# A change to a kernel

A Trainium2 kernel in Tile. Each change is traced through the code before it is run; then its result is given, and at the end why.

## The inputs

From the reference program:

~~~python
D_MODEL = 1024
BATCH = 1
SEQ = 512
DEPTH = 2
HEAD_DIM = 64
HG_HEADS = 4
HG_WIDTH = HG_HEADS * HEAD_DIM
HG_CHUNK = 64
ATT_HEADS = 8
ATT_KV_HEADS = 2
ATT_WIDTH = ATT_HEADS * HEAD_DIM
ATT_KV_WIDTH = ATT_KV_HEADS * HEAD_DIM
WINDOW = 128
ROPE_THETA = 10000.0
SG_GROUPS = 4
SG_WIDTH = SG_GROUPS * HEAD_DIM
SG_CHUNK = 128
MIX_WIDTH = HG_WIDTH + ATT_WIDTH + SG_WIDTH
IN_SPLITS = (HG_WIDTH, HG_WIDTH, HG_WIDTH, HG_WIDTH,
             ATT_WIDTH, ATT_KV_WIDTH, ATT_KV_WIDTH,
             SG_WIDTH, SG_WIDTH)
IN_WIDTH = sum(IN_SPLITS)
D_FF = 2816
PLE_DIM = 256
N_NORMS = 8
EPS = 1e-6
MASK_VALUE = -1e30
LB_FLOOR = 1e-30
kernel_name = "hybrid_hgrn2_swa_sink_sgu_macaron"
_drawn_inputs = setup_inputs
def setup_inputs(seed: int = 0) -> dict:
    key = jax.random.key(seed)
    ks = jax.random.split(key, 20)
    def nrm(k, shape, scale):
        return jax.random.normal(k, shape, jnp.float32) * scale
    x = nrm(ks[0], (BATCH, SEQ, D_MODEL), 1.0)
    p = nrm(ks[1], (DEPTH, BATCH, SEQ, PLE_DIM), 1.0)
    positions = (jnp.arange(SEQ, dtype=jnp.int32)[None, :]
                 + jax.random.randint(ks[2], (BATCH, 1), 0, 1024, dtype=jnp.int32))
    return {
        "x": x,
        "p": p,
        "positions": positions,
        "norm_gains": 1.0 + nrm(ks[3], (DEPTH, N_NORMS, D_MODEL), 0.05),
        "w_in": nrm(ks[4], (DEPTH, D_MODEL, IN_WIDTH), D_MODEL ** -0.5),
        "w_out": nrm(ks[5], (DEPTH, MIX_WIDTH, D_MODEL), MIX_WIDTH ** -0.5),
        "ffn1_gate_up": nrm(ks[6], (DEPTH, D_MODEL, 2 * D_FF), D_MODEL ** -0.5),
        "ffn1_down": nrm(ks[7], (DEPTH, D_FF, D_MODEL), D_FF ** -0.5),
        "ffn2_gate_up": nrm(ks[8], (DEPTH, D_MODEL, 2 * D_FF), D_MODEL ** -0.5),
        "ffn2_down": nrm(ks[9], (DEPTH, D_FF, D_MODEL), D_FF ** -0.5),
        "hgrn_lb_logits": nrm(ks[10], (DEPTH, HG_WIDTH), 0.5),
        "hgrn_norm_gain": 1.0 + nrm(ks[11], (DEPTH, HEAD_DIM), 0.05),
        "attn_sinks": nrm(ks[12], (DEPTH, ATT_HEADS), 0.5),
        "sg_ln_gain": 1.0 + nrm(ks[13], (DEPTH, SG_WIDTH), 0.05),
        "sg_spatial_w": nrm(ks[14], (DEPTH, SG_GROUPS, SG_CHUNK, SG_CHUNK), SG_CHUNK ** -0.5),
        "sg_spatial_b": 1.0 + nrm(ks[15], (DEPTH, SG_GROUPS, SG_CHUNK), 0.1),
        "ple_proj": nrm(ks[16], (DEPTH, PLE_DIM, D_MODEL), PLE_DIM ** -0.5),
        "ple_gate": nrm(ks[17], (DEPTH, D_MODEL, D_MODEL), D_MODEL ** -0.5),
    }
def setup_inputs(seed=0):
    import zlib
    import numpy as np
    out = dict(_drawn_inputs(seed))
    spreads = {}
    factors = {'attn_sinks': 7.766, 'sg_ln_gain': 3.297, 'hgrn_norm_gain': 3.585}
    for name, (base, spread) in spreads.items():
        noise = np.random.default_rng([zlib.crc32(name.encode()), seed]).standard_normal(out[name].shape)
        drawn = base * np.exp(spread * noise) if base else spread * noise
        out[name] = __import__('jax').numpy.asarray(drawn.astype(out[name].dtype))
    for name, factor in factors.items():
        out[name] = (out[name] * factor).astype(out[name].dtype)
    return out
~~~

## The kernel

This version passes the check below. Parts that the changes do not touch are left out, as marked.

~~~python
import math
from contextlib import ExitStack, contextmanager
from functools import partial
import numpy as np
import concourse.bass as bass
import concourse.tile as tile
from concourse import mybir
from concourse._compat import with_exitstack
F32 = mybir.dt.float32
F32R = mybir.dt.float32r
I32 = mybir.dt.int32
U8 = mybir.dt.uint8
BF16 = mybir.dt.bfloat16
AF = mybir.ActivationFunctionType
ALU = mybir.AluOpType
AX = mybir.AxisListType
PSUM = bass.MemoryType.PSUM
P = 128
D = 1024
S = 512
NT = S // P
KD = D // P
DFF = 2816
KF = DFF // P
EPS = 1e-6
NLEV = 7
TINY = 1e-30
CUT = 2.0 ** -60
ALL = slice(None)
def shape_constants():
# ... lines 31 to 37 left out
    for lv in range(NLEV):
# ... lines 39 to 45 left out
        second = tt[(tt // s) % 2 == 1]
        for i, t in enumerate(second):
            base = t // (2 * s) * 2 * s
            lmask[base:base + s, lv, i] = 1
# ... lines 50 to 63 left out
def kernel_body(ctx: ExitStack, tc: tile.TileContext, a: dict, out: bass.AP, phases=None):
    nc = tc.nc
    seq = phases or [(l, f) for l in range(2) for f in ("ffn1", "mix", "ffn2", "ple")]
    const = ctx.enter_context(tc.tile_pool(name="const", bufs=1))
    dpool = ctx.enter_context(tc.tile_pool(name="dpool", bufs=1, space=bass.MemoryType.DRAM))
    hT_pool = ctx.enter_context(tc.tile_pool(name="hT", bufs=5))
    wpool = ctx.enter_context(tc.tile_pool(name="w", bufs=5))
    small = ctx.enter_context(tc.tile_pool(name="small", bufs=8))
    psum = ctx.enter_context(tc.tile_pool(name="psum", bufs=2, space=PSUM))
    bpool = ctx.enter_context(tc.tile_pool(name="boundary", bufs=1))
    upool = ctx.enter_context(tc.tile_pool(name="tiles", bufs=1))
    U_BUFS = {"r": 5, "h": 8}
    PHASE = {"ffn": {"u": (4, 1024), "s": (4, 1024), "x": (4, 1024), "z": (5, 1024)},
# ... lines 77 to 79 left out
    def open_phase(kind):
        cur.update(kind=kind, pool=tc.alloc_tile_pool(name=f"{kind}{len(cur)}", reuse_waits="tile"))
    def close_phase():
        cur["pool"].release()
    def ctile(name, shape, dt=F32, bufs=1):
        return const.tile(shape, dt, tag=name, name=name, bufs=bufs)
    PS_BUFS = {"pg": 2, "pm": 4, "pt": 2}
    def ps(name, tag):
        return psum.tile([P, 512], F32, tag=tag, name=name, bufs=PS_BUFS[tag])
    def ut(name, tag, dt=F32):
        if tag in U_BUFS:
            return upool.tile([P, 512], dt, tag=tag, name=name, bufs=U_BUFS[tag])
        n, w = PHASE[cur["kind"]][tag]
        return cur["pool"].tile([P, w], dt, tag=tag, name=name, bufs=n)
    def bt(name):
        return ut(name, "r")
    def sm(name, w=1, tag="n"):
        return small.tile([P, 8], F32, tag="sm" + tag, name=name)[:, :w]
    def load_const(name, src, shape=None, dt=F32):
        t = ctile(name, shape or list(src.shape), dt)
        nc.sync.dma_start(t[:], src)
        return t
    HN = [slice(0, 512), slice(512, 1024)]
    def tsl(t):
        return slice(t * P, (t + 1) * P)
    ident = load_const("ident", a["c_ident"])
    h = [[ut("h", "h") for _ in range(2)] for _ in range(NT)]
    mhalf = ctile("mhalf", [P, 8])
    nc.vector.memset(mhalf[:], -0.5)
    WST = 2
    newest = {}
    def split_lo(out_, in_, hi, eng=nc.vector):
        newest["lo"] = eng.tensor_tensor(out=out_, in0=in_, in1=hi.bitcast(F32), op=ALU.subtract)
    def cast_hi(out_, in_):
        newest["hi"] = nc.scalar.copy(out_, in_)
    @contextmanager
    def behind(marks):
        with ExitStack() as st:
            for x in marks or ():
                st.enter_context(tc.issue_after(x.ins))
            yield
    def marks():
        return newest["hi"], newest["lo"]
    def w_pair():
        return tuple(wpool.tile([P, 1024], F32R, tag=x, name=x) for x in ("whi", "wlo"))
    def load_w(view, k=None, utag=None, eng=nc.vector):
        st = wpool.tile([P, 1024], F32, tag="wst", name="wst", bufs=WST)
        nc.sync.dma_start(st[:].rearrange("p (a b) -> p a b", a=k) if k else st[:], view)
        if isinstance(utag, list):
            hi, lo = utag
        elif utag and PHASE[cur["kind"]][utag][1] == 1024:
            hi, lo = ut("uwh", utag, F32R), ut("uwl", utag, F32R)
        elif utag:
            his = [ut("uwh", utag, F32R) for _ in range(2)]
            los = [ut("uwl", utag, F32R) for _ in range(2)]
            for n in range(2):
                cast_hi(his[n][:], st[:, n * 512:(n + 1) * 512])
                split_lo(los[n][:], st[:, n * 512:(n + 1) * 512], his[n][:], eng)
            return lambda c, w=512: (his[c // 512][:, c % 512:c % 512 + w], los[c // 512][:, c % 512:c % 512 + w])
        else:
            hi, lo = w_pair()
        cast_hi(hi[:], st[:])
        split_lo(lo[:], st[:], hi[:], eng)
        return lambda c, w=512: (hi[:, c:c + w], lo[:, c:c + w])
    def pow_mhalf(v, w=1, tag="n"):
        r = sm("r", w, tag)
        nc.gpsimd.tensor_tensor(out=r, in0=v, in1=mhalf[:, :w], op=ALU.pow)
        return r
    def load_gain(l, i):
        g = []
        for n in range(2):
            g.append(bpool.tile([P, 512], F32, tag="gain", name=f"gain{l}{i}{n}", bufs=4))
            tc.keep_in_program_order(nc.sync.dma_start(g[n][:], a["norm_gains"][l, i:i + 1, HN[n]].to_broadcast([P, 512])))
        return g
    def post_tile(t, parts, g, scale):
        sums = sm("ssq", 2)
        tmp = [bt("tmp") for _ in range(2)]
        v = sm("v")
        for n in range(2):
            nc.scalar.activation(tmp[n][:], parts[n], AF.Square, scale=1.0 / 32, accum_out=sums[:, n:n + 1])
            if n:
                nc.vector.tensor_scalar(out=v, in0=sums[:, 0:1], scalar1=sums[:, 1:2], scalar2=EPS, op0=ALU.add, op1=ALU.add)
            nc.vector.scalar_tensor_tensor(out=tmp[n][:], in0=parts[n], scalar=scale, in1=g[n][:],
                                           op0=ALU.mult, op1=ALU.mult)
        r = pow_mhalf(v)
        for n in range(2):
            nc.vector.scalar_tensor_tensor(out=h[t][n][:], in0=tmp[n][:], scalar=r, in1=h[t][n][:],
                                     op0=ALU.mult, op1=ALU.add)
    def big(name):
        return hT_pool.tile([P, 4, S], F32R, tag="hT", name=name)
    def new_hT(name, by_tile):
        return by_tile, [big(f"{name}{i}") for i in range(4)]
    def hT_cut(hT, q, t):
        by_tile, x = hT
        if by_tile:
            return x[t][:, q, :].rearrange("p (j s) -> p j s", j=4), x[t][:, 2 + q, :].rearrange("p (j s) -> p j s", j=4)
        return x[q][:, :, tsl(t)], x[2 + q][:, :, tsl(t)]
    def pre_tile(t, g, hT, tag="pt", later=False):
        ss = sm("ss", 2)
        hn = [bt("hn") for _ in range(2)]
        for n in range(2):
            newest["sq"] = nc.scalar.activation(hn[n][:], h[t][n][:], AF.Square, scale=1.0 / 32, accum_out=ss[:, n:n + 1])
        v = sm("v")
        nc.vector.tensor_scalar(out=v, in0=ss[:, 0:1], scalar1=ss[:, 1:2], scalar2=EPS, op0=ALU.add, op1=ALU.add)
        r = pow_mhalf(v)
        for n in range(2):
            newest["hn"] = nc.vector.scalar_tensor_tensor(out=hn[n][:], in0=h[t][n][:], scalar=r, in1=g[n][:], op0=ALU.mult, op1=ALU.mult)
        def turn(tag=tag, pin=lambda x: x):
            for q in range(2):
                pt = ps("ptr", tag)
                for j in range(4):
                    pin(nc.tensor.transpose(pt[:, j * P:(j + 1) * P], hn[q][:, j * P:(j + 1) * P], ident[:]))
                p3 = pt[:].rearrange("p (j s) -> p j s", j=4)
                hi, lo = hT_cut(hT, q, t)
                nc.scalar.copy(hi, p3)
                nc.vector.tensor_tensor(out=lo, in0=p3, in1=hi.bitcast(F32), op=ALU.subtract)
        if later:
            return turn
        turn()
    def split_ps(pt, name, tag):
        hi, lo = tag if isinstance(tag, list) else (ut(name + "h", tag, F32R), ut(name + "l", tag, F32R))
        nc.scalar.copy(hi[:], pt)
        nc.vector.tensor_tensor(out=lo[:], in0=pt, in1=hi[:].bitcast(F32), op=ALU.subtract)
        return hi, lo
    def mm3(acc, lhs, rhs, first, last, pin=lambda x: x):
        (lh, ll), (rh, rl) = lhs, rhs
        pin(nc.tensor.matmul(acc, lh, rh, start=first, stop=False))
        pin(nc.tensor.matmul(acc, lh, rl, start=False, stop=False))
        pin(nc.tensor.matmul(acc, ll, rh, start=False, stop=last))
    def mm1(acc, lhs, rhs, x, first, last):
        nc.tensor.matmul(acc, lhs[x == 2], rhs[x == 1], start=first, stop=last)
    def cut(pair, sl):
        return pair[0][:, sl], pair[1][:, sl]
    def hT_k(hT, k, tok):
        by_tile, x = hT
        if by_tile:
            t, c = tok.start // P, slice(k % 4 * P, (k % 4 + 1) * P)
            return x[t][:, k // 4, c], x[t][:, 2 + k // 4, c]
        return x[k // 4][:, k % 4, tok], x[2 + k // 4][:, k % 4, tok]
    def in_order(ins):
        return tc.keep_in_program_order(ins)
    TAIL, TURN = 4, {4: 0, 6: 1}
    chains, turns = [], {}
    def turn(t, **kw):
        if t in turns:
            turns.pop(t)(**kw)
    FT = [0, 2]
    HALVES = [slice(0, 256), slice(256, 512)]
    def ffn(l, w_gu, w_down, i, ends, hook):
        def w_view(mp, gu, q):
            c0 = gu * DFF + mp * 256
            return w_gu[q * 512:(q + 1) * 512, c0:c0 + 256].rearrange("(k p) c -> p k c", p=P)
        def four(x):
            return x[:].rearrange("p (a b) -> p a b", a=4)
        open_phase("ffn")
        S = {x: [ut(f"S{x}{y}", "s" if x < 3 else "x", F32R) for y in "hl"] for x in (1, 2, 3, 4)}
        raw1 = [ut("wraw", "z") for _ in range(4)]
        first = [(ut("uwh", "u", F32R), ut("uwl", "u", F32R)) for _ in range(2)]
        w = {}
        for gu in range(2):
            for q in range(2):
                st = wpool.tile([P, 1024], F32, tag="wst", name="wst", bufs=WST)
                tc.keep_in_program_order(nc.sync.dma_start(four(st), w_view(0, gu, q)))
                hi, lo = first[q] if gu == 0 else w_pair()
                cast_hi(hi[:], st[:])
                split_lo(lo[:], st[:], hi[:], nc.gpsimd if gu == q == 0 and i == 0 else nc.vector)
                w[gu, q] = hi, lo
                if q and not gu:
                    yield marks()
        yield
        hT = hTs[i]
        turn(0)
        turn(1)
        def whole(half, q, staged=True):
            x = wpool.tile([P, 1024], F32, tag="wst", name="A32", bufs=WST) if staged else ut("A32", "z")
            hi, lo = (hT[1][y][:, :, HALVES[half]].bitcast(F32) for y in (q, 2 + q))
            nc.vector.tensor_tensor(out=four(x), in0=hi, in1=lo, op=ALU.add)
            return x
        def make(n, x, y, op, out):
            nc.vector.tensor_tensor(out=out[:], in0=x[:], in1=y[:], op=op)
            nc.scalar.copy(S[n][0][:], out[:])
        def low(n, x):
            split_lo(S[n][1][:], x[:], S[n][0][:])
        raws = {}
        def load_raw(mp):
            raws[mp] = raw1 if mp == 1 else [ut("wraw", "z" if mp % 2 else "u") for _ in range(4)] if mp < NMP else []
            for j, x in enumerate(raws[mp]):
                pin(nc.sync.dma_start(four(x), w_view(mp, j % 2, j // 2)))
        def split(x):
            hi, lo = w_pair()
            nc.scalar.copy(hi[:], x[:])
            split_lo(lo[:], x[:], hi[:])
            return hi, lo
        def sub(out, x, y):
            nc.vector.tensor_tensor(out=out[:], in0=x[:], in1=y[:], op=ALU.subtract)
        def operands(mp):
            b11, b12, b21, b22 = raws[mp]
            load_raw(mp + 1)
            yield split(b11)
            yield split(b21)
            sub(b11, b12, b11)
            yield split(b11)
            sub(b11, b22, b11)
            sub(b21, b21, b11)
            yield split(b11)
            sub(b12, b22, b12)
            yield split(b22)
            yield split(b12)
            yield split(b21)
        def moving(kind):
            if kind in S:
                hi, lo = S[kind]
                return lambda k: (hi[:, k * 256:(k + 1) * 256], lo[:, k * 256:(k + 1) * 256])
            half, q = kind
            tok = HALVES[half]
            return lambda k: (hT[1][q][:, k, tok], hT[1][2 + q][:, k, tok])
        A11, A12, A22 = (0, 0), (0, 1), (1, 1)
        MS = [("M1", A11), ("M2", A12), ("M5", 1), ("M6", 2), ("M3", 4), ("M7", 3), ("M4", A22)]
        NMP = KF // 2
        gd = [dpool.tile([P, 1024], F32, tag=f"gd{m}", name=f"gd{m}", bufs=2) for m in range(NMP)]
        def pin(ins):
            return tc.keep_in_program_order(ins)
        def product(acc, w, kind, fresh):
            mv = moving(kind)
            for m in range(2):
                for k in range(4):
                    (wh, wl), (ah, al) = w, mv(k)
                    c = slice(k * 256 + m * P, k * 256 + m * P + P)
                    for n, (x, y) in enumerate([(wh, ah), (wh, al), (wl, ah)]):
                        pin(nc.tensor.matmul(acc[:, m * 256:(m + 1) * 256], x[:, c], y, start=fresh and m == k == n == 0,
                                             stop=m == 1 and k == 3 and n == 2, skip_group_check=True))
        def stream():
            for mp in range(2, NMP):
                for (name, kind), w in zip(MS, operands(mp)):
                    yield mp, name, kind, w
        ahead, queue = stream(), []
        def prefetch(n=1):
            for _ in range(n):
                x = next(ahead, None)
                if x:
                    queue.append(x)
        def plain(acc, w, m, gu, tok):
            mms = [(k, x) for x in range(3) for k in range(KD)]
            for k, x in mms:
                hi, lo = w[gu, k // 4]
                c = slice((k % 4) * 256 + m * P, (k % 4) * 256 + m * P + P)
                pin(nc.tensor.matmul(acc[m, gu][:, tok], (hi if x < 2 else lo)[:, c], hT_k(hT, k, tok)[x == 1],
                                     start=(k, x) == mms[0], stop=(k, x) == mms[-1]))
        def store(mp, G):
            pin(nc.sync.dma_start(gd[mp][:], G[:]))
        acc = {(m, gu): ps(f"gu{m}{gu}", ("pg", "pm")[m]) for m in range(2) for gu in range(2)}
        def plain_out(m):
            sg = ut("sg", "r")
            nc.scalar.activation(sg[:], acc[m, 0][:], AF.Silu)
            nc.vector.tensor_tensor(out=sg[:], in0=acc[m, 1][:], in1=sg[:], op=ALU.mult)
            pin(nc.sync.dma_start(gd[0][:, m * 512:(m + 1) * 512], sg[:]))
        LOOK = 4
        st_ = {}
        def m2(x):
            return x[:].rearrange("p (m s) -> p m s", m=2)
        def g_half(G, half):
            return G[:].rearrange("p (m s) -> p m s", m=2)[:, :, HALVES[half]]
        def step(mp, name, kind, w):
            d = st_.setdefault(mp, {})
            if name in ("M1", "M2", "M5"):
                b = {"M1": "X", "M2": "Y", "M5": "Z"}[name]
                d[b] = ps(b, ("pg", "pt")[mp % 2] if b == "X" else "pm")
            bank = {"M2": "Y", "M5": "Z", "M3": "Z"}.get(name, "X")
            product(d[bank][:], w, kind, name in ("M1", "M2", "M5"))
            X, Y, Z = (d.get(x) for x in "XYZ")
            add = nc.vector.tensor_tensor
            if name == "M2":
                d["c11"] = ut("c11", "r")
                nc.scalar.copy(d["c11"][:], X[:])
                add(out=d["c11"][:], in0=Y[:], in1=d["c11"][:], op=ALU.add)
                nc.scalar.activation(d["c11"][:], d["c11"][:], AF.Silu)
            if name == "M5":
                d["c22"] = ut("c22", "r")
                nc.scalar.copy(d["c22"][:], Z[:])
            if name == "M6":
                d["c12"] = ut("c12", "r")
                nc.scalar.copy(d["c12"][:], X[:])
            if name == "M3":
                d["G"] = ut("g", "z") if mp > NMP - 3 else wpool.tile([P, 1024], F32, tag="wst", name="g", bufs=WST)
                add(out=d["c12"][:], in0=Z[:], in1=d["c12"][:], op=ALU.add)
                add(out=g_half(d["G"], 0), in0=m2(d["c12"]), in1=m2(d["c11"]), op=ALU.mult)
            if name == "M7":
                add(out=d["c22"][:], in0=X[:], in1=d["c22"][:], op=ALU.add)
            if name == "M4":
                sg = ut("sg", "r")
                nc.scalar.activation(sg[:], X[:], AF.Silu)
                add(out=g_half(d["G"], 1), in0=m2(sg), in1=m2(d["c22"]), op=ALU.mult)
                store(mp, d["G"])
        def mp1(name, w):
            step(1, name, dict(MS)[name], w)
        load_raw(1)
        b11, b12, b21, b22 = raws[1]
        with tc.manual_schedule(engines={mybir.EngineType.Activation, mybir.EngineType.DVE}):
            w1 = split(b11)
            w2 = split(b21)
            for gu in range(2):
                for m in range(2):
                    plain(acc, w, m, gu, HALVES[0])
                    if 2 * gu + m in FT:
                        turn(2 + FT.index(2 * gu + m), pin=pin)
            a21, a22 = whole(1, 0), whole(1, 1)
            make(1, a21, a22, ALU.add, a22)
            sub(b11, b12, b11)
            low(1, a22)
            w5 = split(b11)
            for gu in range(2):
                plain(acc, w, 0, gu, HALVES[1])
            plain_out(0)
            a11 = whole(0, 0, False)
            make(3, a11, a21, ALU.subtract, a21)
            make(2, a22, a11, ALU.subtract, a11)
            sub(b11, b22, b11)
            low(2, a11)
            for gu in range(2):
                plain(acc, w, 1, gu, HALVES[1])
            plain_out(1)
            load_raw(2)
            w6 = split(b11)
            mp1("M1", w1)
            sub(b21, b21, b11)
            a12 = whole(0, 1)
            make(4, a12, a11, ALU.subtract, a12)
            mp1("M2", w2)
            sub(b12, b22, b12)
            low(4, a12)
            w3 = split(b22)
            mp1("M5", w5)
            low(3, a21)
            w7 = split(b12)
            mp1("M6", w6)
            w4 = split(b21)
        prefetch(1)
        mp1("M3", w3)
        prefetch(1)
        mp1("M7", w7)
        held = (1, "M4", A22, w4)
        while True:
            prefetch(LOOK - len(queue))
            if not queue:
                break
            x = queue.pop(0)
            if x[:2] == (5, "M2"):
                hook(0)
            if x[1] == "M4" and x[0] < NMP - 1:
                held = x
                continue
            if x[1] == "M4":
                step(*held)
            step(*x)
            if x[1] == "M2" and x[0] < NMP - 1:
                step(*held)
        ORD = {0: "pt", 1: "pg", 2: "pm", 3: "pm"}
        accs = {}
        ws, gs = {}, {}
        def down(t, k):
            for n in range(2):
                if not k:
                    accs[t, n] = ps(f"acc{t}{n}", ORD[t])
                mm3(accs[t, n][:], cut(gs[k], tsl(t)), ws[k](n * 512), k == 0, False)
        for k in range(KF):
            if k == 4:
                gpost, npre = ends()
            if k == 6:
                hook(1)
            ws[k] = load_w(w_down[k * P:(k + 1) * P, :])
            if k % 2 == 0:
                gl, gh = ut("gl", "z", F32R), ut("gh", "z", F32R)
                nc.sync.dma_start(gl[:].bitcast(F32), gd[k // 2][:])
                nc.scalar.copy(gh[:], gl[:].bitcast(F32))
                nc.vector.tensor_tensor(out=gl[:], in0=gl[:].bitcast(F32), in1=gh[:].bitcast(F32), op=ALU.subtract)
            gs[k] = tuple(x[:, (k % 2) * 512:(k % 2 + 1) * 512] for x in (gh, gl))
            if k < KF - TAIL:
                for t in range(NT):
                    down(t, k)
        def parts(t):
            return [accs[t, n][:] for n in range(2)]
        for t in range(NT):
            tail = [(n, k) for n in range(2) for k in range(KF - TAIL, KF)]
            if t == NT - 1:
                early(i + 1)
                for e in range(2):
                    post_tile(e, parts(e), gpost, 0.5)
                    turns[e] = npre(e, later=True)
                tail.sort(key=lambda x: x[1])
            for u, (n, k) in enumerate(tail):
                mm3(accs[t, n][:], cut(gs[k], tsl(t)), ws[k](n * 512), False, k == KF - 1, pin)
                if t == NT - 1 and u in TURN and (u == 4 or seq[i + 1][1] == "mix"):
                    with behind(() if TURN[u] else (newest["sq"], newest["hn"])):
                        turn(TURN[u], tag=("pg", "pt")[TURN[u]], pin=pin)
        for t in (2, 3):
            chains.append((t, parts(t), gpost, 0.5, npre))
        close_phase()
    def mix_w(l, j):
        return a["w_in"][l][j * 256:(j + 1) * 256, 1792:].rearrange("(k p) c -> p k c", p=P), 2
    def ple_w(l, k):
        return a["ple_gate"][l, k * P:(k + 1) * P, :], None
    got = {}
    def early(i):
        l, f = seq[i]
        view = mix_w if f == "mix" else ple_w
        got[i] = []
        if f == "mix":
            x = big("w0")
            got[i].append(load_w(*view(l, 0), [x[:, y:y + 2, :].rearrange("p a b -> p (a b)") for y in (0, 2)]))
        got[i].append(load_w(*view(l, len(got[i]))))
    def ple(l, i, ends):
        open_phase("ple")
# ... lines 492 to 494 left out
        for j in range(2):
            nc.sync.dma_start(raw[j][:].rearrange("p (t c) -> p t c", t=2),
                              a["p"][l, 0, j * 256:(j + 1) * 256, :].rearrange("(t p) c -> p t c", p=P))
        wg = got[i]
        for k in range(1, KD):
            wg.append(load_w(*ple_w(l, k), (held["b"], held["c"][:2], held["c"][2:])[k - 1] if k < 4 else None))
            if k == 4:
                wp = [load_w(a["ple_proj"][l, x * P:(x + 1) * P, :], utag="a") for x in range(2)]
# ... lines 503 to 507 left out
        PT = [8, 2]
        pT = []
        def turn_p():
            for k in range(2):
                pt = ps("ppT", "pt")
                for t in range(NT):
                    nc.tensor.transpose(pt[:, tsl(t)], raw[t // 2][:, (t % 2) * 256 + k * P:(t % 2) * 256 + (k + 1) * P], ident[:])
                pT.append(split_ps(pt[:], "pT", held["q"][2 * k:2 * k + 2]))
        def embed(t, pj):
            for n in range(2):
                for k in range(2):
                    mm3(pj[n][:], cut(pT[k], tsl(t)), wp[k](n * 512), k == 0, k == 1)
        for t in range(NT):
            pj = [ps("pj", "pm") for n in range(2)]
            gt = [ps("gate", "pg") for n in range(2)]
            if t == NT - 1 and nturns[0]:
                nturns[0]()
            if t:
# ... lines 526 to 532 left out
            turn(t)
            for u, (n, k) in enumerate(steps):
                mm3(gt[n][:], hT_k(hT, k, tsl(t)), wg[k](n * 512), k == ks[0], k == ks[-1])
                if u == PT[0]:
                    turn(t + 1)
                    if not t:
                        turn_p()
                if t == NT - 1 and u == PT[1] and nturns[1]:
                    nturns[1]()
            if not t:
                embed(t, pj)
            if t < NT - 1:
                ys = []
                for n in range(2):
                    y = ut("y", "t") if t else ys0[n]
                    nc.scalar.activation(y[:], gt[n][:], AF.Sigmoid)
                    nc.vector.tensor_tensor(out=y[:], in0=pj[n][:], in1=y[:], op=ALU.mult)
                    ys.append(y[:])
                post_tile(t, ys, gpost, 1.0)
                nturns[t] = npre(t, later=True)
                if t == NT - 2 and nturns[t]:
                    turns[t] = nturns[t]
        def last():
            for n in range(2):
                y = bt("y")
                nc.scalar.activation(y[:], gt[n][:], AF.Sigmoid)
                nc.vector.tensor_tensor(out=pj[n][:], in0=pj[n][:], in1=y[:], op=ALU.mult)
            return [x[:] for x in pj]
        chains.append((NT - 1, last, gpost, 1.0, npre))
        close_phase()
    mixers = any(f == "mix" for _, f in seq)
    C = {}
    def mix_setup():
# ... lines 566 to 568 left out
        lm = ut("lmst", "r")
        nc.sync.dma_start(lm[:, :NLEV * 64], a["c_lmask"])
        nc.vector.tensor_copy(C["lmask"][:], lm[:, :NLEV * 64])
        C["spans"] = ctile("spans", [P, 8 * P], F32R)
        for i in range(2):
            st = ut("spst", "r")
            nc.sync.dma_start(st[:], a["c_spans"][:, i * 512:(i + 1) * 512])
            nc.vector.tensor_copy(C["spans"][:, i * 512:(i + 1) * 512], st[:])
        lb = ctile("lb", [P, 8, 4])
        lg = ctile("lg", [P, 4])
        nc.sync.dma_start(lg[:].rearrange("p (l c) -> p l c", l=2), a["hgrn_lb_logits"].rearrange("l (c p) -> p l c", p=P))
        mx, e, sm_, pr = ctile("lbm", [P, 2]), ctile("lbe", [P, 4]), ctile("lbs", [P, 2]), ctile("lbp", [P, 4])
        nc.vector.tensor_tensor(out=mx[:], in0=lg[:, 0:2], in1=lg[:, 2:4], op=ALU.max)
        for l in range(2):
            nc.vector.tensor_tensor(out=e[:, 2 * l:2 * l + 2], in0=lg[:, 2 * l:2 * l + 2], in1=mx[:], op=ALU.subtract)
        pl = nc.scalar.preload_act_table_set("natural_log_exp_and_others")
        with tc.issue_after(tc.keep_in_program_order(pl).ins):
            nc.scalar.activation(e[:], e[:], AF.Exp)
            nc.vector.tensor_tensor(out=sm_[:], in0=e[:, 0:2], in1=e[:, 2:4], op=ALU.add)
            nc.vector.reciprocal(sm_[:], sm_[:])
            for l in range(2):
                nc.vector.tensor_tensor(out=pr[:, 2 * l:2 * l + 2], in0=e[:, 2 * l:2 * l + 2], in1=sm_[:], op=ALU.mult)
            LB, A_, CC, CA, KD_, OM, T0, T1 = (lb[:, i, :] for i in range(8))
            nc.vector.tensor_tensor(out=LB[:, 0:2], in0=pr[:, 0:2], in1=pr[:, 0:2], op=ALU.subtract)
            nc.vector.tensor_tensor(out=LB[:, 2:4], in0=pr[:, 0:2], in1=pr[:, 2:4], op=ALU.add)
            nc.vector.tensor_tensor(out=LB[:, 2:4], in0=LB[:, 2:4], in1=pr[:, 0:2], op=ALU.subtract)
            nc.vector.tensor_scalar(out=T0, in0=LB, scalar1=TINY, scalar2=None, op0=ALU.max)
            nc.vector.tensor_tensor(out=KD_, in0=T0, in1=LB, op=ALU.subtract)
            nc.vector.tensor_scalar(out=T1, in0=T0, scalar1=1.0 / CUT, scalar2=1.0, op0=ALU.mult, op1=ALU.min)
            nc.vector.tensor_scalar(out=T0, in0=T0, scalar1=CUT, scalar2=None, op0=ALU.max)
            nc.scalar.activation(T0, T0, AF.Ln)
            nc.scalar.activation(T1, T1, AF.Ln)
            nc.vector.tensor_tensor(out=A_, in0=T0, in1=T1, op=ALU.add)
            nc.vector.tensor_scalar(out=OM, in0=LB, scalar1=-1.0, scalar2=1.0, op0=ALU.mult, op1=ALU.add)
            nc.vector.tensor_scalar(out=CC, in0=OM, scalar1=CUT, scalar2=None, op0=ALU.max)
            nc.scalar.activation(CC, CC, AF.Ln)
            nc.vector.tensor_tensor(out=CA, in0=CC, in1=A_, op=ALU.subtract)
        C["lb"] = dict(A=A_, c=CC, cA=CA, kd=KD_, om=OM)
        pi = ut("pi", "r", I32)
        nc.sync.dma_start(pi[:], a["positions"].to_broadcast([P, S]))
        ang = ut("ang", "r")
        nc.vector.tensor_copy(ang[:], pi[:])
# ... lines 611 to 617 left out
        MAGIC = 1.5 * 2 ** 23
        for nm, turn, off in (("sin", 0.0, 0.0), ("cos", 0.25, math.pi / 2)):
            tb = ctile(nm, [P, S])
            n_ = ut("nturn", "r")
            nc.vector.tensor_scalar(out=n_[:], in0=ang[:], scalar1=float(np.float32(1 / (2 * math.pi))), scalar2=turn, op0=ALU.mult, op1=ALU.add)
            nc.vector.tensor_scalar(out=n_[:], in0=n_[:], scalar1=MAGIC, scalar2=None, op0=ALU.add)
            nc.vector.tensor_scalar(out=n_[:], in0=n_[:], scalar1=MAGIC, scalar2=None, op0=ALU.subtract)
            src = ang
            for cst in (C1, C2, C3, C4):
                nc.vector.scalar_tensor_tensor(out=tb[:], in0=n_[:], scalar=-cst, in1=src[:], op0=ALU.mult, op1=ALU.add)
                src = tb
            if off:
                nc.vector.tensor_scalar(out=tb[:], in0=tb[:], scalar1=float(np.float32(off)), scalar2=None, op0=ALU.add)
            nc.vector.tensor_scalar(out=tb[:], in0=tb[:], scalar1=3.1415925, scalar2=-3.1415925, op0=ALU.min, op1=ALU.max)
            C[nm] = tb
        for nm in ("sin", "cos"):
# ... lines 634 to 638 left out
    def mix_params(l):
        d = {}
        d["sink"] = ctile("sink", [P, 8], bufs=2)
        nc.sync.dma_start(d["sink"][:], a["attn_sinks"][l:l + 1, :].to_broadcast([P, 8]))
        d["hgain"] = ctile("hgain", [P, 64], bufs=2)
        nc.sync.dma_start(d["hgain"][:], a["hgrn_norm_gain"][l:l + 1, :].to_broadcast([P, 64]))
        d["lng"] = ctile("lng", [P, 256])
        nc.sync.dma_start(d["lng"][:], a["sg_ln_gain"][l:l + 1, :].to_broadcast([P, 256]))
        d["sgb"] = ctile("sgb", [P, 4], bufs=2)
        nc.sync.dma_start(d["sgb"][:], a["sg_spatial_b"][l].rearrange("g t -> t g"))
        raw = ut("sgw", "r")
        nc.sync.dma_start(raw[:].rearrange("p (g s) -> p g s", g=4), a["sg_spatial_w"][l].rearrange("g t s -> t g s"))
        triu = ut("triu", "r")
        nc.sync.dma_start(triu[:, :P], a["c_triu"])
        pt = ps("wT", "pt")
        for g in range(4):
            nc.tensor.transpose(pt[:, tsl(g)], raw[:, tsl(g)], ident[:])
        d["wT"] = ctile("wT", [P, 512])
        nc.vector.tensor_tensor(out=d["wT"][:].rearrange("p (g s) -> p g s", g=4), in0=pt[:].rearrange("p (g s) -> p g s", g=4),
                                in1=triu[:, :P].unsqueeze(1).to_broadcast([P, 4, P]), op=ALU.mult)
        return d
    def mix(l, i, ends, prms):
        yield from mix_body(l, i, ends, prms)
    def mix_body(l, i_, ends, prms):
        W = a["w_in"][l]
        tt, stt, ts_ = nc.vector.tensor_tensor, nc.vector.scalar_tensor_tensor, nc.vector.tensor_scalar
        act = nc.scalar.activation
        def rows_cols(c0, in_l=0):
            return [load_w(W[j * 256:(j + 1) * 256, c0:c0 + 512].rearrange("(k p) c -> p k c", p=P), 2,
                           "e" if j < in_l else None) for j in range(4)]
        def cols(c0):
            return [load_w(W[q * 512:(q + 1) * 512, c0:c0 + 256].rearrange("(k p) c -> p k c", p=P), 4) for q in range(2)]
        def tok_gemm(w, t, name):
            acc = ps(name, "pg")
            turn(t)
            for k in range(KD):
                if k == 3:
                    turn(t + 1)
                mm3(acc[:], hT_k(hT, k, tsl(t)), w[k // 2]((k % 2) * 512), k == 0, k == KD - 1)
            return acc
        def chan_gemm(w, m, name):
            acc = ps(name, "pg")
            for k in range(KD):
                mm3(acc[:], w[k // 4]((k % 4) * 256 + m * P, P), hT_k(hT, k, ALL), k == 0, k == KD - 1)
            return acc
# ... lines 684 to 704 left out
        def lact(*args, **kw):
            with tc.issue_after(pl.ins):
                act(*args, **kw)
# ... lines 708 to 744 left out
        def gates(i):
            g, e = gt[i], ut("ge", "t")
            lact(e[:], g[:], AF.Abs)
            lact(e[:], e[:], AF.Exp, scale=-1.0)
            lact(e[:], e[:], AF.Ln, bias=1.0)
            stt(out=e[:], in0=g[:], scalar=0.0, in1=e[:], op0=ALU.min, op1=ALU.subtract)
            lact(e[:], e[:], AF.Exp)
            nc.gpsimd.tensor_tensor(out=g[:].rearrange("p (a d) -> p a d", d=64), in0=e[:].rearrange("p (a d) -> p a d", d=64),
                                    in1=prm["hgain"][:].unsqueeze(1).to_broadcast([P, 8, 64]), op=ALU.mult)
        def vtok(n):
            return vt[n // 2][:, (n % 2) * 256:(n % 2) * 256 + 256]
        oT = [dict() for _ in range(NT)]
        def sgu(n):
            pm = ps("sgm", "pt")
            for g in range(4):
                pin(nc.tensor.matmul(pm[:, g * 64:(g + 1) * 64], prm["wT"][:, tsl(g)], ug[n][:, 256 + g * 64:256 + (g + 1) * 64], start=True, stop=True))
            for g in range(4):
                gs = slice(g * 64, (g + 1) * 64)
                stt(out=ug[n][:, gs], in0=pm[:, gs], scalar=prm["sgb"][:, g:g + 1], in1=ug[n][:, gs], op0=ALU.add, op1=ALU.mult)
        def sg_out(i):
            pt = ps("sgT", "pt")
            for j in range(4):
                pin(nc.tensor.transpose(pt[:, tsl(j)], ug[2 * i + j // 2][:, tsl(j % 2)], ident[:]))
            o = split_ps(pt[:], "osg", "l")
            for j in range(4):
                oT[2 * i + j // 2][6 + j % 2] = cut(o, tsl(j))
        ogs = {}
        KENG = [nc.vector, nc.gpsimd]
        def hgrn(n, c, sh):
            TG = "th"
            E = []
# ... lines 776 to 794 left out
            K, Q = [], []
# ... lines 796 to 855 left out
        def hg_norm(i):
            og, sq = ogs[i], ut("sq", "t")
            o3, q3 = og[:].rearrange("p (a d) -> p a d", d=64), sq[:].rearrange("p (a d) -> p a d", d=64)
            act(sq[:], og[:], AF.Square)
            s8 = sm("s8", 8, "h")
            nc.vector.tensor_reduce(out=s8, in_=q3, axis=AX.X, op=ALU.add)
            ts_(out=s8, in0=s8, scalar1=1.0 / 64, scalar2=EPS, op0=ALU.mult, op1=ALU.add)
            r = pow_mhalf(s8, 8, "h")
            tt(out=og[:], in0=og[:], in1=gt[i][:], op=ALU.mult)
            tt(out=o3, in0=o3, in1=r.unsqueeze(2).to_broadcast([P, 8, 64]), op=ALU.mult)
        ohg = []
        def hg_out(i):
            pt = ps("hgT", "pt")
            for j in range(4):
                nc.tensor.transpose(pt[:, tsl(j)], ogs[i][:, tsl(j)], ident[:])
            if not i:
                ohg.append(big("ohg"))
            o = ohg[0][:, 2 * i, :], ohg[0][:, 2 * i + 1, :]
            nc.scalar.copy(o[0], pt[:])
            nc.vector.tensor_tensor(out=o[1], in0=pt[:], in1=o[0].bitcast(F32), op=ALU.subtract)
            for j in range(4):
                oT[2 * i + j // 2][j % 2] = cut(o, tsl(j))
        def sgu_pair(i):
            sgu(2 * i)
            sgu(2 * i + 1)
            sg_out(i)
        R0, R1 = slice(0, 64), slice(64, 128)
        kd, va, qr = [ut("kd", "p") for _ in range(2)], [], []
        def swap_halves(raw):
            sw = ut("sw", "r")
            for b in range(4):
                nc.sync.dma_start(sw[b * 32:b * 32 + 32, :], raw[(b ^ 1) * 32:(b ^ 1) * 32 + 32, :])
            return sw
        def rope(raw, sw, outs):
            t1 = ut("t1", "r")
            nc.gpsimd.tensor_tensor(out=t1[:], in0=raw[:], in1=C["cos"][:], op=ALU.mult)
            tt(out=raw[:], in0=sw[:], in1=C["sin"][:], op=ALU.mult)
            for rows, dst in outs:
                tt(out=dst[rows, :], in0=raw[rows, :], in1=t1[rows, :], op=ALU.add)
        def keys(raw, sw):
            rope(raw, sw, [(R0, kd[0]), (R1, kd[1])])
            nc.scalar.copy(kd[0][R1, :], kd[0][R0, :])
            nc.scalar.copy(kd[1][R0, :], kd[1][R1, :])
        def values_tok(raw, sw):
            pt = ps("avp", "pm")
            for n in range(NT):
                pin(nc.tensor.transpose(pt[:, tsl(n)], raw[:, tsl(n)], ident[:]))
            va.append(ut("va", "l"))
            nc.scalar.copy(va[0][:], pt[:])
        def query(raw, sw):
            q = ut("qr", "p")
            rope(raw, sw, [(ALL, q)])
            qr.append(q)
        fin = []
        LK = 7
# ... lines 911 to 920 left out
            def half_cols(c0):
                return [load_w(W[:, c0:c0 + P].rearrange("(k p) c -> p k c", p=P), KD)]
# ... lines 923 to 940 left out
        def pin(ins):
            return tc.keep_in_program_order(ins)
        def attention(n):
# ... lines 944 to 973 left out
            PT = {}
# ... lines 975 to 996 left out
        X = [3, 3, 2, 8, 4, 2]
        def go(k):
            for _ in range(k):
                next(fill, None)
# ... lines 1001 to 1037 left out
        for _ in fill:
# ... lines 1039 to 1042 left out
        def out_gemm(t, keep):
            acc = [ps("wo", ("pg", "pt")[t % 2]) for n in range(2)]
            keep.append([x[:] for x in acc])
            first = 5 if t == NT - 1 else 4
            for n, k in [(n, k) for k in ks[:first] for n in range(2)] + [(n, k) for n in range(2) for k in ks[first:]]:
                mm3(acc[n][:], oT[t][k], wo[k](n * 512), k == ks[0], k == ks[-1], pin)
                yield
        def load_h(t):
            h[t] = [ut("h", "h") for _ in range(2)]
            for n in range(2):
                nc.sync.dma_start(h[t][n][:], aways[i_][t][n][:])
        for t in range(NT):
            load_h(t)
        U = [5, 1, 11, 13, 4, 2]
# ... lines 1057 to 1082 left out
    PRE = {"ffn1": 0, "mix": 2, "ffn2": 4, "ple": 6}
    hTs, aways = {}, {}
    def make_pre(i):
        if i >= len(seq):
            def fin(t, later=False):
                for n in range(2):
                    nc.sync.dma_start(out[0, tsl(t), HN[n]], h[t][n][:])
# ... lines 1090 to 1095 left out
        away = [[dpool.tile([P, 512], F32, tag=f"away{t}{n}", name=f"away{t}{n}") for n in range(2)] for t in range(NT)]
        aways[i] = away
        def pre(t, tag="pt", later=False):
            todo_ = pre_tile(t, g, hTs[i], tag, later)
            for n in range(2):
                nc.scalar.dma_start(away[t][n][:], h[t][n][:])
            return todo_
        return pre
    def maker(i):
        def ends():
            l, f = seq[i]
            return load_gain(l, PRE[f] + 1), make_pre(i + 1)
        return ends
    prms = {}
    state = {"setup": not mixers}
    def hook_for(i):
        def hook(part):
            if i + 1 < len(seq) and seq[i + 1][1] == "mix":
                if part and not state["setup"]:
                    mix_setup()
                    state["setup"] = True
                if not part:
                    prms[i + 1] = mix_params(seq[i + 1][0])
        return hook
    def phase(i):
        l, f = seq[i]
        if f == "mix":
            return mix(l, i, maker(i), prms)
        if f == "ple":
            return ple(l, i, maker(i))
        return ffn(l, a[f + "_gate_up"][l], a[f + "_down"][l], i, maker(i), hook_for(i))
    def drain(gen):
        for _ in gen:
            pass
# ... lines 1130 to 1132 left out
    def load_x(t):
        for n in range(2):
            nc.sync.dma_start(h[t][n][:], a["x"][0, tsl(t), HN[n]])
# ... lines 1136 to 1149 left out
        todo = list(chains)
# ... lines 1151 to 1162 left out
_INS = ["x", "p", "positions", "norm_gains", "w_in", "w_out", "ffn1_gate_up", "ffn1_down", "ffn2_gate_up", "ffn2_down",
        "hgrn_lb_logits", "hgrn_norm_gain", "attn_sinks", "sg_ln_gain", "sg_spatial_w", "sg_spatial_b", "ple_proj", "ple_gate"]
def kernel(**inputs):
# ... lines 1166 to 1171 left out
    for name, arr in named.items():
        arrays[f"in_{name}_dram"] = arr
        aps[name] = nc.dram_tensor(f"in_{name}_dram", arr.shape, mybir.dt.from_np(arr.dtype), kind="ExternalInput").ap()
    o = nc.dram_tensor("out_0_dram", (1, S, D), F32, kind="ExternalOutput").ap()
# ... lines 1176 to 1180 left out
~~~

## The check

Each version is built for the chip and then run in the instruction-level simulator with its race detector on. The run must end, and the outputs must be finite and agree with the reference within bounds. A version can fail by a data race, a semaphore race, a deadlock, NaN or inf, wrong values, a read of memory that it has not written, or a refusal by the build. The simulator fills memory that was never written with NaN and refuses most reads of bytes that still belong to an earlier tile. Tile gives a tile its slot at its first write; tiles of one tag take their slots in the order in which the code first writes them, while other ready work may be reordered; a deadlock over slots is found when the kernel is built. The race detector takes semaphore waits and drains, with what follows from them, as order. Queue order serves between TensorE's matmuls and transposes, except in the row-tile case below; on another engine it does not order a compute instruction's write after an earlier compute instruction's read, whatever the distance. It also counts as data races, when nothing orders them, two engines on one PSUM bank and 32-partition quadrant, reads included; two matmuls from different row tiles of one tiling mode into one bank and quadrant; and two Pool instructions in which different Q7 cores both read or both write the same 16 partitions, the cores being counted from each operand's start partition. A wait on an engine's compute instruction covers its earlier compute instructions. Most reads of SBUF or PSUM bytes last written under another tensor's name are refused, padding included.

## Change 1, to the kernel above

~~~diff
--- before.py
+++ after.py
@@ -224,6 +224,7 @@
         if t in turns:
             turns.pop(t)(**kw)
     FT = [0, 2]
+    FAST = [4, 5, 6, 7, 8]
     HALVES = [slice(0, 256), slice(256, 512)]
     def ffn(l, w_gu, w_down, i, ends, hook):
         def w_view(mp, gu, q):
@@ -265,10 +266,10 @@
             raws[mp] = raw1 if mp == 1 else [ut("wraw", "z" if mp % 2 else "u") for _ in range(4)] if mp < NMP else []
             for j, x in enumerate(raws[mp]):
                 pin(nc.sync.dma_start(four(x), w_view(mp, j % 2, j // 2)))
-        def split(x):
+        def split(x, c=ALL):
             hi, lo = w_pair()
-            nc.scalar.copy(hi[:], x[:])
-            split_lo(lo[:], x[:], hi[:])
+            nc.scalar.copy(hi[:, c], x[:, c])
+            split_lo(lo[:, c], x[:, c], hi[:, c])
             return hi, lo
         def sub(out, x, y):
             nc.vector.tensor_tensor(out=out[:], in0=x[:], in1=y[:], op=ALU.subtract)
@@ -297,6 +298,7 @@
         MS = [("M1", A11), ("M2", A12), ("M5", 1), ("M6", 2), ("M3", 4), ("M7", 3), ("M4", A22)]
         NMP = KF // 2
         gd = [dpool.tile([P, 1024], F32, tag=f"gd{m}", name=f"gd{m}", bufs=2) for m in range(NMP)]
+        gsum = {m: dpool.tile([P, 1024], F32, tag=f"gs{m}", name=f"gs{m}", bufs=2) for m in FAST}
         def pin(ins):
             return tc.keep_in_program_order(ins)
         def product(acc, w, kind, fresh):
@@ -327,6 +329,13 @@
                                      start=(k, x) == mms[0], stop=(k, x) == mms[-1]))
         def store(mp, G):
             pin(nc.sync.dma_start(gd[mp][:], G[:]))
+        def sums(mp, G):
+            x = wpool.tile([P, 1024], F32, tag="wst", name="gsum", bufs=WST)
+            s2, s3, s1, s4 = (x[:, j * 256:(j + 1) * 256] for j in range(4))
+            a11, a21, a12, a22 = (G[:, j * 256:(j + 1) * 256] for j in range(4))
+            for o, y, z, op in ((s1, a21, a22, ALU.add), (s2, s1, a11, ALU.subtract), (s3, a11, a21, ALU.subtract), (s4, a12, s2, ALU.subtract)):
+                nc.vector.tensor_tensor(out=o, in0=y, in1=z, op=op)
+            pin(nc.sync.dma_start(gsum[mp][:], x[:]))
         acc = {(m, gu): ps(f"gu{m}{gu}", ("pg", "pm")[m]) for m in range(2) for gu in range(2)}
         def plain_out(m):
             sg = ut("sg", "r")
@@ -370,6 +379,8 @@
                 nc.scalar.activation(sg[:], X[:], AF.Silu)
                 add(out=g_half(d["G"], 1), in0=m2(sg), in1=m2(d["c22"]), op=ALU.mult)
                 store(mp, d["G"])
+                if mp in FAST:
+                    sums(mp, d["G"])
         def mp1(name, w):
             step(1, name, dict(MS)[name], w)
         load_raw(1)
@@ -418,6 +429,41 @@
         prefetch(1)
         mp1("M7", w7)
         held = (1, "M4", A22, w4)
+        ready, kept = [], {}
+        def halves(x):
+            return x[:, :512], x[:, 512:]
+        loads = []
+        def load(j):
+            mp = FAST[j]
+            if not j:
+                kept["T"] = [ut("T", "u") for _ in range(2)]
+                kept["O"] = [ut("O", "u") for _ in range(2)] + [ut("O", "s") for _ in range(2)]
+                kept["Q"] = [ut("Q", "s") for _ in range(2)]
+            e = wpool.tile([P, 1024], F32, tag="wst", name="wst", bufs=WST)
+            pin(nc.sync.dma_start(e[:], w_down[2 * mp * P:(2 * mp + 1) * P, :]))
+            pin(nc.sync.dma_start(kept["O"][j][:], w_down[(2 * mp + 1) * P:(2 * mp + 2) * P, :]))
+            loads.append((e, load_g([(slice(0, 256), gd[mp][:, :256]), (slice(256, 1024), gsum[mp][:, :768])])))
+        def prepare(j):
+            if j == 1:
+                kept["U"] = [ut("U", "x") for _ in range(2)]
+                kept["O"] += [ut("O", "x")]
+                kept["Q"] += [ut("Q", "x")]
+            e, gl = loads[j]
+            o, t, q = kept["O"][j], kept["T"][j % 2], halves(kept["Q"][j // 2])[j % 2]
+            (b11, b12), (b21, b22), (t1, t2) = halves(e), halves(o), halves(t)
+            for x, y, z in ((t1, b12, b11), (t2, b22, t1), (b12, b22, b12), (q, b21, t2)):
+                nc.vector.tensor_tensor(out=x, in0=y, in1=z, op=ALU.subtract)
+            ready.append((split_g(*gl), split(t), split(e)))
+        def load_g(cuts):
+            gl = ut("gl", "z", F32R)
+            for c, src in cuts:
+                pin(nc.sync.dma_start(gl[:, c].bitcast(F32), src))
+            return gl, slice(0, cuts[-1][0].stop)
+        def split_g(gl, w_):
+            gh = ut("gh", "z", F32R)
+            nc.scalar.copy(gh[:, w_], gl[:, w_].bitcast(F32))
+            nc.vector.tensor_tensor(out=gl[:, w_], in0=gl[:, w_].bitcast(F32), in1=gh[:, w_].bitcast(F32), op=ALU.subtract)
+            return gh, gl
         while True:
             prefetch(LOOK - len(queue))
             if not queue:
@@ -425,41 +471,80 @@
             x = queue.pop(0)
             if x[:2] == (5, "M2"):
                 hook(0)
+            if x[:2] == (NMP - 1, "M7"):
+                load(0)
+                prepare(0)
+                load(1)
             if x[1] == "M4" and x[0] < NMP - 1:
                 held = x
                 continue
             if x[1] == "M4":
                 step(*held)
+                prepare(1)
             step(*x)
             if x[1] == "M2" and x[0] < NMP - 1:
                 step(*held)
         ORD = {0: "pt", 1: "pg", 2: "pm", 3: "pm"}
-        accs = {}
+        accs = {(t, n): ps(f"acc{t}{n}", ORD[t]) for t in (2, 3, 0, 1) for n in range(2)}
+        C11, C12, C21, C22 = ([accs[t, n] for t in ts] for ts in ((0, 1), (2, 3)) for n in range(2))
+        def three(acc, lhs, rhs, first, last):
+            (lh, ll), (rh, rl) = lhs, rhs
+            for x, (u, v) in enumerate(((lh, rh), (lh, rl), (ll, rh))):
+                pin(nc.tensor.matmul(acc, u, v, start=first and not x, stop=last and x == 2, skip_group_check=True))
+        def quarter(c, ga, ja, w, jw, start, stop=False):
+            for e in range(2):
+                three(c[e][:], cut(ga, slice(ja * 256 + e * P, ja * 256 + e * P + P)), cut(w, slice(jw * 512, jw * 512 + 512)), start, stop)
+        for j in range(len(FAST)):
+            if j == len(ready):
+                prepare(j)
+            if j and j + 1 < len(FAST):
+                load(j + 1)
+            ga, wt, we = ready[j]
+            m1 = (C11, ga, 0, we, 0, not j)
+            todo = [(C22, ga, 1, wt, 1, not j), (C21, ga, 2, we, 1, not j)]
+            todo = [m1] + todo if j == len(FAST) - 1 else todo + [m1]
+            for x in todo + [(C12, ga, 3, wt, 0, not j)]:
+                quarter(*x, j == len(FAST) - 1)
+        U, CC = ([x[:, :512], x[:, 512:]] for x in kept["U"])
+        for e in range(2):
+            nc.scalar.copy(U[e], C11[e][:])
+            nc.vector.tensor_tensor(out=U[e], in0=C22[e][:], in1=U[e], op=ALU.add)
+        for e in range(2):
+            nc.vector.tensor_tensor(out=CC[e], in0=C21[e][:], in1=U[e], op=ALU.add)
+        for e in range(2):
+            nc.vector.tensor_tensor(out=CC[e], in0=C12[e][:], in1=CC[e], op=ALU.add)
+        wq = {}
+        for j, mp in enumerate(FAST):
+            gb = split_g(*load_g([(slice(0, 512), gd[mp][:, 512:]), (slice(512, 768), gsum[mp][:, 768:])]))
+            wo_ = split(kept["O"][j])
+            if j % 2 == 0:
+                wq = split(kept["Q"][j // 2], slice(0, 512 * min(2, len(FAST) - j)))
+            quarter(C11, gb, 0, wo_, 0, False)
+            quarter(C21, gb, 1, wq, j % 2, False)
+            quarter(C12, gb, 2, wo_, 1, False)
         ws, gs = {}, {}
+        KS = [2 * mp + x for mp in range(NMP) if mp not in FAST for x in range(2)]
         def down(t, k):
             for n in range(2):
-                if not k:
-                    accs[t, n] = ps(f"acc{t}{n}", ORD[t])
-                mm3(accs[t, n][:], cut(gs[k], tsl(t)), ws[k](n * 512), k == 0, False)
-        for k in range(KF):
-            if k == 4:
+                three(accs[t, n][:], cut(gs[k], tsl(t)), ws[k](n * 512), k == KS[0] and t > 1 and n == 1, False)
+        for u, k in enumerate(KS):
+            if u == 0:
                 gpost, npre = ends()
-            if k == 6:
+            if u == 1:
                 hook(1)
             ws[k] = load_w(w_down[k * P:(k + 1) * P, :])
             if k % 2 == 0:
-                gl, gh = ut("gl", "z", F32R), ut("gh", "z", F32R)
-                nc.sync.dma_start(gl[:].bitcast(F32), gd[k // 2][:])
-                nc.scalar.copy(gh[:], gl[:].bitcast(F32))
-                nc.vector.tensor_tensor(out=gl[:], in0=gl[:].bitcast(F32), in1=gh[:].bitcast(F32), op=ALU.subtract)
+                gh, gl = split_g(*load_g([(slice(0, 1024), gd[k // 2][:])]))
             gs[k] = tuple(x[:, (k % 2) * 512:(k % 2 + 1) * 512] for x in (gh, gl))
-            if k < KF - TAIL:
+            if u < len(KS) - TAIL:
                 for t in range(NT):
                     down(t, k)
         def parts(t):
+            for n in range(t < 2, 2):
+                nc.vector.tensor_tensor(out=accs[t, n][:], in0=accs[t, n][:], in1=(U, CC)[t > 1 and n][t % 2], op=ALU.add)
             return [accs[t, n][:] for n in range(2)]
         for t in range(NT):
-            tail = [(n, k) for n in range(2) for k in range(KF - TAIL, KF)]
+            tail = [(n, k) for n in range(2) for k in KS[-TAIL:]]
             if t == NT - 1:
                 early(i + 1)
                 for e in range(2):
@@ -467,7 +552,7 @@
                     turns[e] = npre(e, later=True)
                 tail.sort(key=lambda x: x[1])
             for u, (n, k) in enumerate(tail):
-                mm3(accs[t, n][:], cut(gs[k], tsl(t)), ws[k](n * 512), False, k == KF - 1, pin)
+                three(accs[t, n][:], cut(gs[k], tsl(t)), ws[k](n * 512), False, k == KS[-1])
                 if t == NT - 1 and u in TURN and (u == 4 or seq[i + 1][1] == "mix"):
                     with behind(() if TURN[u] else (newest["sq"], newest["hn"])):
                         turn(TURN[u], tag=("pg", "pt")[TURN[u]], pin=pin)
~~~

### Trace

1. Hunks in order.
- `FAST = [4..8]`: five of NMP = 11 blocks.
- `split(x, c)`: column subset of a whi/wlo pair (bufs 5 each).
- `gsum`: DRAM tiles [128,1024].
- `sums`: one "wst" tile (bufs 2), four DVE ops, DMA out; called after `store` at M4 for mp in FAST.
- `load`, `prepare`, `load_g`, `split_g`: T, O, Q, U tiles on "u", "s", "x" (4 slots each); gl, gh on "z" (5 slots); `e` on "wst".
- Loop: `load(0); prepare(0); load(1)` at (10, M7), `prepare(1)` at (10, M4).
- `accs` built up front; `three`, `quarter`; fast products into pm, pt, pg; U, CC; KS loop; `parts` adds into PSUM.
The driver that consumes `chains` is left out.

2. Do the sums form the product? G columns are m*512 + half*256, so a11 = G[:256], a21 = G[256:512], a12 = G[512:768], a22 = G[768:]. gsum holds [s2|s3|s1|s4]. Then ga = [a11|s2|s3|s1] and gb = [a12|a22|s4]. With t1 = b12−b11, t2 = b22−t1, b12 := b22−b12, q = b21−t2: we = [b11|b22−b12], wt = [t1|t2]. First loop: C11 = a11·b11 (P1), C22 = s2·t2 (P6), C21 = s3·(b22−b12) (P7), C12 = s1·t1 (P5). U = P1+P6; CC = P7+U+P5, which is the true C22 share. Later C11 += a12·b21, C21 += a22·q, C12 += s4·b22. `parts`: t<2 adds U at n=1 (P5+P3+U); t≥2 adds U at n=0 (P7+U+a22·(b21−t2)) and CC at n=1. All four match the Winograd form, and `[t % 2]` matches e.

3. PSUM flags. `start = not j` opens all eight banks at j=0. C22 restarts through `k == KS[0] and t > 1 and n == 1`, after U has read it; `three` limits `start` to x = 0. On hardware, continuing after `stop` is sound: the Trainium skill, "PSUM — Partial Sum Buffer", states that last_mm has no observable effect on hardware and that hardware allows a synchronised mid-group read; for the simulator, every matmul in `three` has `skip_group_check=True`. Each `parts` add has one PSUM input and an fp32 output. `parts(0)`, `parts(1)` follow their tails, since t = 0..2 tails are traced before t = 3; each t appears once in the printed lines. Banks: pm 4, pt 2, pg 2, first written C22, C21 (pm), C11 (pt, pg), C12, after X, Y, Z of mp 10 are read by step code.

4. Indices. KS = 0..7, 18..21, twelve entries; TAIL gives 18..21. Q tiles: 2+1, j//2 reaches 2. O tiles: 2+2+1 = 5. At j=4, `split(kept["Q"][2], slice(0, 512))` covers only the half written by `prepare(4)`, and `quarter` uses jw = 0. gb writes 768 columns and reads ja ≤ 2. `load(j+1)` runs for j = 1,2,3; loads[2] exists before `prepare(2)`. gd and gsum for mp 4..8 are written before (10, M7). Coverage closes.

5. Moment of the early loads. mp 9's M4 is held: at (9, M4) `held = x`; at (10, M2) `x[0] < NMP - 1` is false, so it runs only at (10, M4). At (10, M7), before M7's step: G9 (mp 9 > 8, tag "z") is live until held M4 and its store; G10 ("z") was written at (10, M3) and lives until (10, M4).

6. "z" slots. raw9 (odd, four z tiles) was all split during prefetch. Live: G9, G10, gl0 (`load(0)`), gh0 (`prepare(0)`), gl1 (`load(1)`): exactly 5. gh1 in `prepare(1)` follows `step(*held)`, whose store frees G9. gl2 (j=1) comes after G10 and gl0/gh0 are done. Tight, and it closes.

7. "u" slots. raw10 has four u tiles; T0, T1, O0, O1 replace them. `operands(10)` has yielded all seven splits by the time of (10, M7): with LOOK = 4 the queue at (10, M6) already holds M3, M7, M4. The raws free once those splits run, which depends on whi/wlo.

8. whi/wlo slots, 5 each. Order of writes: held9 (M4 of mp 9), then mp 10: M1, M2, M5, M6, M3, M7, M4. held9 stays until (10, M4). After (10, M3) the live pairs are held9, M7(10), M4(10). `prepare(0)` adds `split(t)` and `split(e)`: 5. `prepare(1)` needs two more: M7 is stepped before, held9 just before, so two are free. M4(10) then frees one. At j=2 the j=0 pairs are consumed. Does the earlier prefetch fit? At pop of (10,M1): held9 plus queue M1, M2, M5, M6 = 5, unchanged code. No cycle here.

9. "wst" slots, 2. e0 is freed by `split(e)` in `prepare(0)`; e1 by `prepare(1)`. Neither G9 nor G10 uses wst. In the main loop: G(mp) is written at M3 and held to (mp+1, M2); gsum(mp) is written then, beside G(mp): 2 live. G(mp) is released after `sums` reads it, gsum after its DMA; G(mp+1) is written at (mp+1, M3), later. `mix_params` uses "r". Closed.

10. "s" and "x" slots. S1, S2 hold "s" (4), S3, S4 hold "x" (4). Last readers: S1 at (10, M5), S2 at (10, M6), S4 at (10, M3), S3 at (10, M7). Q0 is first written in `prepare(0)`, after M6: free. O2, Q1, O3 fill "s" to 4. "x": O4, Q2, U, CC, all written after M7: 4. These live until the gb loop or `parts`, and no other tile of those tags is needed. U and CC for t = 2, 3 are read by `parts(t)`, called in `chains.append` before `close_phase()`.

11. Second loop, slots. z: gl, gh per trip, two live, earlier ga tiles consumed. whi: wo_ and wq, two live. Tail: ws for k = 18..21 is four pairs plus one from `early`: 5, the count of the old tail; `early`'s "w0" for mix uses `big`. z tail: gs for k = 18, 20 is four tiles of 5.

12. Operands. `gl` is F32R, loaded through `.bitcast(F32)`, so no cast occurs on the SP queue. e and o are DMA-written F32; only `split` outputs feed matmuls. In `prepare`, t1 reads b12 before `b12` is overwritten; `sums` writes s1 before s2 and s2 before s4; all are tile accesses that Tile tracks. Each DVE op has both SBUF inputs from partition 0. The pinned DMAs follow program order, and O0's DMA waits on raw10 splits, which need no later DMA. SBUF pools gain no tags or widths.

13. Names moved. `gpost, npre = ends()` now runs at u = 0, with hT no longer read after (10, M4). `hook(1)` at u = 1 uses "r" and const tiles. Precision: all products stay three-term hi/lo splits, with the sums taken in fp32.

14. Weighing. No fault certain on any schedule was found. The riskiest point is the "z" tag at (10, M7), with 5 of 5 slots live; it is closed by `prepare(1)` standing after `step(*held)`, whose `store(mp, d["G"])` frees G9. Next is C22's restart, closed by the `k == KS[0] and t > 1 and n == 1` flag after the U read. A slot deadlock from pinned ordering remains the residual risk. The forecast is a pass.

Verdict before the run: it passes the check (chance of passing: 72 in 100).

### Result

The version passed the check.

## Why change 1 passed

A near version read memory that it had not written, or went out of bounds:

~~~text
RuntimeError: Attempt to read data for sbuf tensor Q_2807 (id: 327) accessed memory that's potentially conflicting with
  - S4h_161 (line 93, id: 38)
~~~

From that version to this one (the hunks that bear on the fault; 5 others are left out):

~~~diff
--- before.py
+++ after.py
@@ -267,8 +267,8 @@
             for j, x in enumerate(raws[mp]):
                 pin(nc.sync.dma_start(four(x), w_view(mp, j % 2, j // 2)))
-        def split(x):
+        def split(x, c=ALL):
             hi, lo = w_pair()
-            nc.scalar.copy(hi[:], x[:])
-            split_lo(lo[:], x[:], hi[:])
+            nc.scalar.copy(hi[:, c], x[:, c])
+            split_lo(lo[:, c], x[:, c], hi[:, c])
             return hi, lo
         def sub(out, x, y):
@@ -507,8 +516,8 @@
         wq = {}
         for j, mp in enumerate(FAST):
-            gb = split_g([(slice(0, 512), gd[mp][:, 512:]), (slice(512, 768), gsum[mp][:, 768:])])
+            gb = split_g(*load_g([(slice(0, 512), gd[mp][:, 512:]), (slice(512, 768), gsum[mp][:, 768:])]))
             wo_ = split(kept["O"][j])
             if j % 2 == 0:
-                wq = split(kept["Q"][j // 2])
+                wq = split(kept["Q"][j // 2], slice(0, 512 * min(2, len(FAST) - j)))
             quarter(C11, gb, 0, wo_, 0, False)
             quarter(C21, gb, 1, wq, j % 2, False)
~~~

The weakest point is the odd count of `FAST`. `prepare(j)` writes `q` into `halves(kept["Q"][j // 2])[j % 2]`, two blocks per tile. With five blocks, `kept["Q"][2]` gets only columns 0..511, from `prepare(4)`. It is on tag "x", whose slots held `S[3]` and `S[4]`.

The line that keeps it right is `split(kept["Q"][j // 2], slice(0, 512 * min(2, len(FAST) - j)))`, together with the new argument `c` of `split`. It covers 1024 columns at j = 0 and 2 and 512 at j = 4, where `quarter(C21, gb, 1, wq, j % 2, False)` reads only that half.

The near version called `split(kept["Q"][j // 2])`, so `nc.scalar.copy(hi[:], x[:])` also covered columns 512..1023. The message names `Q_2807` against `S4h_161`. `S4h` belongs to `S[4]` on "x", and `kept["Q"][2]` is the only Q tile on "x", so `Q_2807` is that tile. The rule comes from the check and the message: most reads of bytes last written under another tensor's name are refused. The callers of `split` in `operands` pass `wraw` tiles that a DMA fills in full.

In the near version no matmul used the stale half, so harm on a chip is unlikely (not run). The simulator pass settles nothing about the chip.

The trace in hindsight. Step 4 decided it: at j = 4 the split covers only the half that `prepare(4)` wrote. Step 14 ranked "z" first, but the near version broke at `kept["Q"][2]`.

Step 12 is false in "only `split` outputs feed matmuls": `three` also takes `gh`, `gl` from `split_g` and pairs from `load_w`.

The counts hold: twelve entries in KS, 5 of 5 live on "z" and on whi/wlo, 4 each on "s" and "x". Step 13 rested on left-out lines of `mix_setup` and `make_pre`; step 3 on the left-out driver of `chains`. The pass settles the slot deadlock doubt of step 14.

To carry over. When a tile packs two blocks and the block count is odd, check that every whole-tile read of the last tile is cut to the columns written under its name, even where no later instruction uses the rest.
